# A change to a kernel

A Trainium2 kernel in raw Bass. Each change is traced through the code before it is run; then its result is given, and at the end why.

## The inputs

From the reference program:

~~~python
D_MODEL = 1024
BATCH = 1
SEQ = 512
DEPTH = 1
N_META = 16
GRID_W = 64
Q_BLOCK = 128
HEAD_DIM = 64
ROPE_THETA = 10000.0
EPS = 1e-6
A_HEADS = 8
A_KV_HEADS = 2
A_GROUP = A_HEADS // A_KV_HEADS
A_WIDTH = A_HEADS * HEAD_DIM
A_KV_WIDTH = A_KV_HEADS * HEAD_DIM
B_HEADS = 4
B_VDIM = 2 * HEAD_DIM
B_WIDTH = B_HEADS * B_VDIM
MIX_WIDTH = A_WIDTH + B_WIDTH
IN_WIDTH = A_WIDTH + 2 * A_KV_WIDTH + 3 * B_WIDTH
D_FF = -(-8 * D_MODEL // (3 * 256)) * 256
MLA_HEADS = 8
MLA_Q_RANK = 384
MLA_KV_RANK = 256
MLA_NOPE_DIM = 64
MLA_ROPE_DIM = 32
MLA_V_DIM = 64
MLA_QK_DIM = MLA_NOPE_DIM + MLA_ROPE_DIM
FOX_HEADS = 8
FOX_HEAD_DIM = 64
FOX_WIDTH = FOX_HEADS * FOX_HEAD_DIM
MIX_WIDTH_2 = MLA_HEADS * MLA_V_DIM + FOX_WIDTH
BLOCK_Q = 128
IN_SPLITS = (MLA_Q_RANK, MLA_KV_RANK, MLA_ROPE_DIM, FOX_WIDTH, FOX_WIDTH, FOX_WIDTH, FOX_HEADS)
IN_WIDTH_2 = sum(IN_SPLITS)
PEER_HEADS = 8
N_KEYS = 128
N_EXPERTS = N_KEYS * N_KEYS
PEER_QDIM = 256
PEER_HALF = PEER_QDIM // 2
def setup_inputs(seed=0):
    out = dict(first_inputs(seed))
    for name, value in second_inputs(seed + 1).items():
        if name != "x":
            out[name + "_2"] = value
    return out
def setup_inputs(seed=0):
    import zlib
    import numpy as np
    out = dict(_drawn_inputs(seed))
    spreads = {}
    factors = {'a_q_norm_g': 8.0,
     'a_k_norm_g': 8.0,
     'b_lambda_k1': 8.0,
     'b_lambda_q2': 8.0,
     'b_ada_2': 7.54,
     'norm1_g_2': 8.0,
     'mla_qa_g_2': 8.0,
     'mla_kva_g_2': 8.0,
     'w_uq_2': 2.899,
     'mla_q_g_2': 8.0,
     'mla_k_g_2': 8.0,
     'fox_q_g_2': 8.0,
     'fox_k_g_2': 8.0,
     'norm2_g_2': 8.0}
    for name, (base, spread) in spreads.items():
        noise = np.random.default_rng([zlib.crc32(name.encode()), seed]).standard_normal(out[name].shape)
        drawn = base * np.exp(spread * noise) if base else spread * noise
        out[name] = __import__('jax').numpy.asarray(drawn.astype(out[name].dtype))
    for name, factor in factors.items():
        out[name] = (out[name] * factor).astype(out[name].dtype)
    return out
~~~

## The kernel

This version passes the check below. Parts that the changes do not touch are left out, as marked.

~~~python
from contextlib import ExitStack
import numpy as np
import concourse.bass as bass
from concourse import mybir
ALU = mybir.AluOpType
ACT = mybir.ActivationFunctionType
F32 = mybir.dt.float32
F32R = mybir.dt.float32r
I32 = mybir.dt.int32
U32 = mybir.dt.uint32
AX = mybir.AxisListType
P = 128
D = 1024
KD = D // P
T = 4
META = 16
KEYS = T * P + META
HALF = KEYS // 2
FF = 2816
NF = FF // P
EPS = 1e-6
HD = 64
SCALE = HD ** -0.5
LAM_INIT = 0.2
MLA_QK = 96
MLA_SCALE = MLA_QK ** -0.5
QR, KVR = 384, 256
LAT = 680
HEADS2 = 16
PH, TOPK, NKEYS = 8, 16, 128
SLOTS = PH * TOPK
DT = T - 1
DN = DT * P
NE = NKEYS
AHEAD = 16
CHUNK = 8
NCH = P // CHUNK
UR, VR, GB, RW = 3, 3, 4, 3
NCAND = 16 + 15 * 8
FIRST_ROW, LAST_ROW = 4, 112
LOW = -3.0e38
MASK = -(2.0 ** 100)
CH = 2048
W_IN, W_OUT = 0, 9
W_GU = W_OUT + 4
W_DOWN = W_GU + NF
W_IN2 = W_DOWN + NF // 2
W_LAT = W_IN2 + 9
W_O2 = W_LAT + 3
W_PQ = W_O2 + 4
NCHUNK = W_PQ + 8
WR = 6
C_G1, C_GF, C_N1, C_N2, C_BADA, C_QA, C_KVA, NCOL = 0, 8, 16, 24, 32, 80, 83, 85
K_ID, K_TRIU, K_MASK, K_ONES, K_IOTA, K_FREQ, NCONST = 0, 128, 256, 384, 512, 528, 544
RA_ROPE, RA_SUB, RA_LAM, NRA = 0, 512, 640, 896
RB_C, RB_MQ, RB_MK, RB_FQ, RB_FK, RB_BF, NRB = 0, 1024, 1120, 1216, 1280, 1344, 1352
TWO_PI = 2.0 * np.pi
# ... lines 58 to 60 left out
ROUND = 1.5 * 2.0 ** 23
PI_F = 3.1415925
def build(nc, wst, wada, x_in, meta_in, cols_in, rowsa_in, rowsb_in, rope_in, const_in, pos_in,
          subk_in, peer_u, peer_v, out):
    ctx = ExitStack()
    with ctx:
        def sb(name, shape, dt=F32):
            return ctx.enter_context(nc.sbuf_tensor(name, shape, dt))
        def sem(name):
            return ctx.enter_context(nc.semaphore(name))
        def cut(arena, at, *dims):
            n = int(np.prod(dims))
            v = arena[:, at:at + n]
            if len(dims) == 2:
                return v.rearrange("p (a b) -> p a b", a=dims[0])
            if len(dims) == 3:
                return v.rearrange("p (a b c) -> p a b c", a=dims[0], b=dims[1])
            return v
        def over(ap, n):
            return ap.unsqueeze(len(ap.shape)).broadcast_to([*ap.shape, n])
        def each(ap, n):
            return ap.unsqueeze(1).broadcast_to([ap.shape[0], n, *ap.shape[1:]])
        ps = ctx.enter_context(nc.psum_tensor("ps", [P, 8, 512], F32))
        x = sb("x", [P, T, D])
        big_at = -(-nc.sbuf_base // 32) * 32
        big = sb("big", [P, WR * CH + 4224])
        r2 = sb("r2", [P, 17312])
        r2_at = big_at + 4 * (WR * CH + 4224)
        assert nc.sbuf_base == r2_at + 4 * 17312
        r1 = sb("r1", [P, 11360])
# ... lines 91 to 101 left out
        pos = sb("pos", [P, T], I32)
        ident = const[:, K_ID:K_ID + P]
        triu = const[:, K_TRIU:K_TRIU + P]
        maskt = const[:, K_MASK:K_MASK + P]
        ones = const[:, K_ONES:K_ONES + P]
        iota = const[:, K_IOTA:K_IOTA + 16]
        freq = const[:, K_FREQ:K_FREQ + 16]
        ring = cut(big, 0, WR, CH)
        hT = cut(big, WR * CH, KD, KEYS)
        qz = cut(r1, 0, 16, 512)
        kTa = cut(r1, 8192, 2, KEYS)
# ... lines 113 to 140 left out
        gbc = cut(r2, 6144, KD, P)
        def halves(name, byte, n):
            return nc.alloc_sbuf_tensor_at(name, [P, n], F32R, offset=byte)
        w_hi_f = halves("w_hi", r2_at + 4 * 8192, 2 * CH)
        w_lo_f = halves("w_lo", big_at, WR * CH)
        h_hi_f = halves("h_hi", big_at + 4 * WR * CH, KD * KEYS)
        h_lo_f = halves("h_lo", r2_at + 4 * 13216, KD * 512)
        mid_f = halves("mid", r2_at + 4 * 4096, 2 * CH)
        mid_hi, mid_lo = cut(mid_f, 0, 2, CH), cut(mid_f, 0, KD, 512)
        a_hi_f = halves("a_hi", big_at + 4 * WR * CH, 2 * D)
        a_lo_f = halves("a_lo", big_at + 4 * (WR * CH + 2 * D), 2 * D)
        a_hi, a_lo = cut(a_hi_f, 0, 2, 2, 512), cut(a_lo_f, 0, 2, 2, 512)
        h2_lo_f = halves("h2_lo", r2_at, KD * 512)
        w2_hi_f = halves("w2_hi", big_at + 4 * (WR * CH + 4224 + 17312), 2 * CH)
        h2_lo, w2_hi = cut(h2_lo_f, 0, KD, 512), cut(w2_hi_f, 0, 2, CH)
        o2_hi = cut(h2_lo_f, 0, 2, CH)
        h2_full = cut(r2, 0, KD, 512)
        w_hi, w_lo = cut(w_hi_f, 0, 2, CH), cut(w_lo_f, 0, WR, CH)
        h_hi, h_lo = cut(h_hi_f, 0, KD, KEYS), cut(h_lo_f, 0, KD, 512)
        h_full = cut(r2, 13216, KD, 512)
        kT_mla = cut(r1, 0, 8, 512)
        kT_fox = cut(r1, 4096, 8, 512)
        v_fox = cut(r1, 8192, T, 512)
        qT_mla = cut(r2, 0, 8, 512)
        qT_fox = cut(r2, 4096, 8, 512)
        v_mla = cut(r2, 8192, T, 512)
        lat = cut(r2, 10240, T, LAT)
        qktok = [[cut(r2, at, 8, MLA_QK), cut(r2, at + 768, 8, MLA_QK)] for at in (12960, 14496)]
        ftok = cut(r2, 14496, 4, 4, P)
        lat_junk = cut(r2, 12960, QR)
        fsq = cut(r2, 16544, 256)
        fraw = cut(r2, 16800, 2, 256)
        mixed2 = cut(r2, 10240, T, D)
        latn = cut(big, WR * CH, 640)
        latT = cut(big, WR * CH + 640, 2, 5 * P)
        msq = cut(big, WR * CH + 1920, 2, 8, MLA_QK)
        rp = cut(big, WR * CH + 3456, 4, 8, 16)
        prob2 = cut(big, WR * CH, 4, 512)
        probT2 = cut(big, WR * CH + 2048, 2, 512)
        trig = cut(r1, 10240, 5, T * 16)
        fst = cut(r1, 10560, 3, 16, 4)
        mst = cut(r1, 10752, 3, T, 16)
        logf = cut(r1, 10944, 3, 32)
        fcum = cut(r1, 11040, 2, T, 8)
        lst = cut(r1, 11104, 3, 8)
        sst2 = sst
        qpT = cut(r1, 0, 4, 512)
        subk = cut(r1, 2048, 16, P)
        sc = cut(r2, 0, T * 2048)
        scf = cut(r2, 0, T, 2048)
        h2 = cut(r2, 8192, D)
        xn4 = cut(r2, 14336, 2, D)
        gtmp = cut(r1, 10240, 2, 256)
        keys = cut(r1, 10752, NKEYS)
        r1_at = big_at + 4 * (WR * CH + 4224 + 17312)
        hd_hi = cut(halves("hd_hi", r1_at + 4 * 4096, KD * DN), 0, KD, DN)
        hd_lo = cut(halves("hd_lo", r1_at + 4 * (4096 + KD * DN), KD * DN), 0, KD, DN)
        uraw = cut(r2, 9216, UR, D)
        uT_hi = cut(halves("uT_hi", r2_at + 4 * (9216 + UR * D), D), 0, 2, KD // 2, P)
        uT_lo = cut(halves("uT_lo", r2_at + 4 * (10240 + UR * D), D), 0, 2, KD // 2, P)
        act_ring = cut(r2, 0, AHEAD, DN)
        topv = cut(r2, 14336, 2, TOPK)
        spare = cut(r2, 14368, 2, P)
        cand = cut(r2, 14624, 2, NCAND)
        bestv = cut(r2, 14896, TOPK)
        topi = cut(r2, 14912, T, 2 * SLOTS).bitcast(U32)
        besti = cut(r2, 15936, T, SLOTS).bitcast(U32)
        gate = cut(r2, 16448, T, SLOTS)
        gst = cut(r2, 16960, 2, T * PH)
        stage = cut(big, 0, NKEYS, P)
        one1 = cut(r1, 0, 2, CHUNK, P)
        one2 = cut(r1, 2 * CHUNK * P, 2, CHUNK, P)
        slotT = [gates[:, 0, 0:384], gates[:, 0, 384:768], r1[:, 10240:10624]]
        hot = cut(big, 0, SLOTS, TOPK)
# ... lines 215 to 220 left out
        w_of = cut(big, 4096, 2, DN)
        ew_lo = cut(halves("ew_lo", big_at + 4 * 4096, 2 * DN), 0, 2, DN)
        ew_hi = cut(halves("ew_hi", big_at + 4 * (4096 + 2 * DN), 2 * DN), 0, 2, DN)
        v_hi = cut(halves("v_hi", big_at + 4 * 5632, 2 * D), 0, 2, D)
        vraw = cut(r1, 0, VR, D)
        v_lo = cut(halves("v_lo", r1_at, VR * D), 0, VR, D)
        urows = [cut(big, 8192 + D * i, D) for i in range(RW)]
        vrows = [cut(big, 8192 + D * (RW + i), D) for i in range(RW)]
# ... lines 229 to 240 left out
        gd = nc.dram_tensor("gd", (DT, P, NKEYS * P), F32).ap()
# ... lines 242 to 254 left out
        LAM_EXP, C_EXP, LOG, SINES = 1, 2, 3, 4
        LAM_SUMS, LOGITS, LOG_GATES, ANGLES, GATE_SUMS = 1, 2, 3, 4, 5
# ... lines 257 to 265 left out
        ada_used, gbc_ready, gate_acc, gate_ev = (
            sem(n) for n in ("ada_used", "gbc_ready", "gate_acc", "gate_ev"))
        p2_acc, p2_ev = sem("p2_acc"), sem("p2_ev")
        fx_red, fx_rms, fx_tok, fx_tr, fx_ev = (sem(n) for n in ("fx_red", "fx_rms", "fx_tok", "fx_tr", "fx_ev"))
        fc_acc = sem("fc_acc")
        la_rms, la_n, la_tr, la_T, la_acc, la_ev = (
            sem(n) for n in ("la_rms", "la_n", "la_tr", "la_T", "la_acc", "la_ev"))
        mq_red, mq_rms, mq_tok, mq_tr, mq_ev = (sem(n) for n in ("mq_red", "mq_rms", "mq_tok", "mq_tr", "mq_ev"))
        s2_ready, max2, exp2, pt2, pt2_done, av2, o2_done = (
            sem(n) for n in ("s2_ready", "max2", "exp2", "pt2", "pt2_done", "av2", "o2_done"))
        h2_tr, h2_ev, qp_acc, qp_ev, sk_acc, sk_ev = (
# ... lines 277 to 294 left out
        QK = sum(n < 7 for n, _ in pj_jobs)
        ln_base = [0, 5, 9, 13]
        def chunk(eng, c):
            eng.wait_ge(w_load[c % WR], 16 * (c // WR + 1))
        def high_of(c):
            if c < W_GU:
                return (mid_hi if c < W_OUT + 2 else w2_hi)[:, (c - W_OUT) % 2, :]
            if c < W_LAT:
                return (w_hi if c < W_IN2 else w2_hi)[:, (c - W_GU) % 2, :]
            return (w2_hi if c < W_O2 + 2 else o2_hi)[:, (c - W_O2) % 2, :]
        def split_no(c):
            return c - W_OUT + 1 - (W_O2 - W_LAT if c >= W_O2 else 0)
        def passes(w_parts, h_parts):
            (whi, wlo), (hhi, hlo) = w_parts, h_parts
            return ((whi, hhi), (wlo, hhi), (whi, hlo))
        gate_at = (NF - 5, NF - 3)
        def rows_of(t):
            return P if t < T else META
# ... lines 313 to 319 left out
        NPV = len(pv_jobs)
# ... lines 321 to 326 left out
        def row_step(n):
            return FIRST_ROW + n * (LAST_ROW - FIRST_ROW) // len(rows3)
        def rows_at(i):
            return [n for n in range(len(rows3)) if row_step(n) == i]
        dots_step = [row_step(rows3.index((0, 16 * h + 15))) for h in range(PH)]
        head_step = [max(3 * h, row_step(rows3.index((0, 16 * h))) - 10) for h in range(PH)]
        def tops_at(i):
            return [(h, part) for h in range(PH) for part in range(3) if i == head_step[h] + part]
        def stage_free(eng, t):
            if t:
                for q in range(4):
                    eng.wait_ge(g_out[q], 16 * t)
# ... lines 339 to 354 left out
            def load_u(j):
                if j >= UR:
                    sp.wait_ge(u_tr, 2 * (j - UR) + 2)
                sp.dma_start(uraw[:, j % UR, :], u_by_key[:, j, :]).then_inc(u_load[j % UR], 16)
            def load_v(i):
                if i >= VR:
                    sp.wait_ge(v_acc, i - VR + 1)
                sp.dma_start(vraw[:, i % VR, :], v_by_key[:, i, :]).then_inc(v_load[i % VR], 16)
            def store_gates(t):
                sp.wait_ge(g_ev, 2 * NCH * (t + 1))
                for q in range(4):
                    sp.dma_start(gd[t][:, 4096 * q:4096 * q + 4096], stage[:, 32 * q:32 * q + 32, :].rearrange("p e t -> p (e t)")
                                 ).then_inc(g_out[q], 16)
            def load_gates(b):
                if b % 8 == 0:
                    sp.wait_ge(g_out[b // 8], 16 * DT)
                if b >= 2:
                    sp.wait_ge(w_done, GB * (b - 1))
                sp.dma_start(gring[:, b % 2],
                             gd[:, :, GB * P * b:GB * P * b + GB * P].rearrange("t p n -> p t n")).then_inc(g_in[b % 2], 16)
# ... lines 375 to 405 left out
        def _(pool):
            pool.memset(qz, 0.0).then_inc(setup_pool, 1)
            def split(c):
                chunk(pool, c)
                pool.tensor_copy(high_of(c), ring[:, c % WR, :]).then_inc(w_hi_done, 1)
                pool.wait_ge(w_hi_done, split_no(c))
                pool.tensor_tensor(w_lo[:, c % WR, :], ring[:, c % WR, :], high_of(c).bitcast(F32),
                                   ALU.subtract).then_inc(w_lo_done, 1)
            pool.wait_ge(exp_done, 32)
            split(W_OUT)
            split(W_OUT + 1)
            pool.wait_ge(exp_done, 16 * (T - 1) + 8)
            split(W_OUT + 2)
            split(W_OUT + 3)
            pool.wait_ge(mixt_ev, T)
            for m in range(48):
                if m == 4:
                    pool.wait_ge(out_acc, 4 * T)
                    pool.dma_start(crow, rowsb_in[:, RB_C:RB_C + D].broadcast_to([P, D])).then_inc(crow_in_s, 16)
                if m >= 4:
                    pool.wait_ge(ada_used, m - 3)
                pool.dma_start(adar[:, m % 4, :], wada[m]).then_inc(ada_load[m % 4], 16)
            pool.wait_ge(gate_ev, 2)
            pool.wait_ge(ln_tr, 13)
            pool.memset(ftok, 0.0)
            pool.drain()
            pool.memset(ftok[:, 0:2, :, HD:HD + 1], 1.0)
            pool.memset(ftok[:, 2:4, :, HD + 1:HD + 2], 1.0)
            pool.drain().then_inc(setup_pool, 1)
            pool.wait_ge(exp2, HEADS2 * (T - 1) + 8)
            split(W_O2)
            split(W_O2 + 1)
            pool.wait_ge(w_used, W_PQ)
            pool.dma_start(subk, subk_in).then_inc(subk_in_s, 16)
            for q in range(2, 4):
                pool.wait_ge(g_out[q], 16 * DT)
            for kind, n in rows3:
                rows, got, done, table = ((urows, u_in, u_row, peer_u), (vrows, v_in, v_row, peer_v))[kind]
                if kind == 0 and n % TOPK == 0:
                    pool.wait_ge(idx_ready, n // TOPK + 1)
                if n >= RW:
                    pool.wait_ge(done, n - RW + 1)
                pool.indirect_dma_start(rows[n % RW], None, table, bass.IndirectOffsetOnAxis(ap=idx[:, n:n + 1], axis=0)
                                        ).then_inc(got[n % RW], 16)
        @block.scalar
        def _(act):
            act.dma_start(const[:], const_in).then_inc(const_in_s, 16)
            act.dma_start(cols[:], cols_in).then_inc(const_in_s, 16)
            act.dma_start(xmeta[0:META, :], meta_in).then_inc(x_in_s[4], 16)
            act.dma_start(ropec, rope_in).then_inc(rope_in_s, 16)
            act.dma_start(ropeg, rowsa_in[:, 0:512].broadcast_to([P, 512])).then_inc(rope_in_s, 16)
            act.dma_start(rowsa[:], rowsa_in[:, 512:NRA].broadcast_to([P, NRA - 512])).then_inc(rope_in_s, 16)
            act.dma_start(rowsb[:], rowsb_in[:, D:NRB].broadcast_to([P, NRB - D])).then_inc(rowsb_in_s, 16)
            act.dma_start(pos[:], pos_in).then_inc(rowsb_in_s, 16)
            def norm(layer, tiles, junk):
                for t in tiles:
                    o, n = ln_base[layer] + t, rows_of(t)
                    if layer == 0:
                        act.wait_ge(x_in_s[t], 16)
                        if t == 0:
                            act.wait_ge(setup_dve, 1)
                    elif layer == 2:
                        act.wait_ge(down_add, 2 * (t + 1))
                    else:
                        act.wait_ge(out_add, 16 * (layer // 3) + 4 * (t + 1))
# ... lines 471 to 479 left out
            def pj_sqrt(j):
                n, t = pj_jobs[j]
                r = rows_of(t)
                act.wait_ge(pj_red, j + 1)
                act.activation(qst[0:r, j % 4, 1, :], qst[0:r, j % 4, 0, :], ACT.Sqrt,
                               bias=eps[0:r, :]).then_inc(pj_rms, 1)
            def pj_evac(j):
# ... lines 487 to 492 left out
                if n in (0, 1, 3, 4):
                    h = 4 * n if n < 2 else 8 + 4 * (n - 3)
                    act.activation(qz[0:64, h:h + 4:2, s:s + P], b[0:64], ACT.Copy)
                    act.activation(qz[64:P, h + 1:h + 4:2, s:s + P], b[64:P], ACT.Copy).then_inc(pj_ev, 1)
                elif n == 2:
                    act.activation(kTa[:, :, s:s + r], b[:, :, 0:r], ACT.Copy).then_inc(pj_ev, 1)
                else:
                    act.activation(kTb[:, 2 * (n - 5):2 * (n - 5) + 2, s:s + r], b[:, :, 0:r],
                                   ACT.Copy).then_inc(pj_ev, 1)
            for j, (n, t) in enumerate(pj_jobs):
                r = rows_of(t)
                act.wait_ge(pj_acc, j + 1)
                b = ps[0:r, 4 + j % 4, 0:256]
                if n < 7:
# ... lines 507 to 512 left out
                    if n == 2:
                        act.activation(va[0:r, t, :], b[:, P:256], ACT.Copy)
                    act.activation(raw[0:r, j % 3, 0:w], b[:, 0:w], ACT.Copy)
                else:
                    act.activation(vb[0:r, t, (n - 7) * 256:(n - 6) * 256], b, ACT.Copy)
                act.drain().then_inc(pj_raw, 1)
                if 1 <= j <= QK:
# ... lines 520 to 524 left out
            def high_part(c):
                chunk(act, c)
                if W_GU + 2 <= c < W_LAT:
                    act.wait_ge(w_used, c - 1 if c < W_IN2 else max(c - 1, W_IN2))
                act.activation(high_of(c), ring[:, c % WR, :], ACT.Copy).then_inc(w_hi_done, 1)
            def softmax(s):
                act.wait_ge(max_ready, s + 1)
                if s >= 4:
                    act.wait_ge(pt_ready, pv_of[s - 4] + 1)
                act.activation(prob[:, s % 4, :].rearrange("p (a b) -> p a b", a=2),
                               ps[:, 2 * (s % 2):2 * (s % 2) + 2, 0:HALF], ACT.Exp, scale=SCALE,
                               bias=sst[:, 1, s:s + 1], accum_out=sst[:, 2, s:s + 1])
                act.drain().then_inc(exp_done, 1)
            def prob_evac(p):
                act.wait_ge(pt_ready, p + 1)
                if p >= 2:
                    act.wait_ge(av_ready, p - 1)
                act.activation(probT[:, p % 2, 0:512], ps[:, 4 + p % 2, :], ACT.Copy).then_inc(pta_done, 1)
            for i in range(NPV + 1):
                if i < NPV:
# ... lines 545 to 553 left out
            def mix_and_norm(first, layer, junk):
                for t in range(T + 1):
                    if t < T:
                        act.wait_ge(mixt_tr, first + t + 1)
                        act.activation(h_hi[:, :, t * P:(t + 1) * P],
                                       ps[:, 0:2, :].rearrange("p a (b n) -> p (a b) n", n=P),
                                       ACT.Copy).then_inc(mixt_ev, 1)
                    if t == 0 and first:
                        act.wait_ge(w_lo_done, split_no(W_O2 + 1))
# ... lines 563 to 567 left out
            def high_act(g):
                if g >= 2:
                    act.wait_ge(w_used, W_DOWN + g - 1)
                act.activation(a_hi[:, g % 2], aT[:, 2 * g:2 * g + 2, :], ACT.Copy).then_inc(a_hi_done, 1)
            high_part(W_GU)
            high_part(W_GU + 1)
            act.wait_ge(crow_in_s, 16)
            act.activation(ctmp, crow, ACT.Exp, scale=-1.0, bias=zero[:]).then_inc(once_act, 1)
            for f in range(NF):
# ... lines 577 to 583 left out
                for g in range(2):
                    if f == gate_at[g] + 1:
                        act.wait_ge(gate_acc, g + 1)
                        act.activation(gates[:, g, :].rearrange("p (a b) -> p a b", a=2),
                                       ps[:, 4 + 2 * g:6 + 2 * g, :], ACT.Copy).then_inc(gate_ev, 1)
            high_act(1)
            for g in range(2, NF // 2):
# ... lines 591 to 596 left out
            def fx_sqrt(k):
                act.wait_ge(fx_red, k + 1)
                act.activation(fst[:, 1, k, :], fst[:, 0, k, :], ACT.Sqrt, bias=eps[:]).then_inc(fx_rms, 1)
            def fx_evac(k):
                n, t = 3 + k // T, k % T
                dst = qT_fox if n < 5 else kT_fox
                h = 4 * ((n - 3) % 2)
                act.wait_ge(fx_tr, k + 1)
                act.activation(dst[:, h:h + 4, t * P:(t + 1) * P],
                               ps[:, k % 4, :].rearrange("p (a n) -> p a n", a=4), ACT.Copy).then_inc(fx_ev, 1)
            def latent_squares(t):
                for i, (at, n) in enumerate(((0, QR), (QR, KVR))):
                    act.drain()
                    act.activation(lat_junk[:, 0:n], lat[:, t, at:at + n], ACT.Square, scale=n ** -0.5, bias=zero[:],
                                   accum_out=lst[:, 0, 2 * t + i:2 * t + i + 1])
                if t == T - 1:
                    act.drain()
                    act.activation(lst[:, 1, :], lst[:, 0, :], ACT.Sqrt, bias=eps[:]).then_inc(la_rms, 1)
            for j in range(9 * T):
                n, t = j // T, j % T
                k = j - 3 * T
                act.wait_ge(p2_acc, j + 1)
                if t == 0 and 1 <= n < 8:
                    high_part(W_IN2 + n + 1)
                b = ps[:, 4 + j % 4, 0:256]
                if n < 3:
                    first = 256 * ((n + 2) % 3)
                    w = min(256, LAT - first)
                    act.activation(lat[:, t, first:first + w], b[:, 0:w], ACT.Copy)
                elif n < 7:
                    if k >= 1:
                        act.wait_ge(fx_red, k)
                    if k >= 2:
                        act.wait_ge(fx_tok, k - 1)
                    act.activation(fsq, b, ACT.Square, scale=1 / 8, bias=zero[:])
                    act.activation(fraw[:, k % 2, :], b, ACT.Copy)
                else:
                    act.activation(v_fox[:, t, 256 * (n - 7):256 * (n - 6)], b, ACT.Copy)
                act.drain().then_inc(p2_ev, 1)
                if n == 1 and t == T - 1:
                    act.wait_ge(once_dve, ANGLES)
                    act.activation(trig[:, 0:2, :], trig[:, 2:4, :], ACT.Sin, bias=zero[:]).then_inc(once_act, 1)
                if n == 0 and t == T - 1:
                    act.wait_ge(once_dve, LOGITS)
                    act.activation(logf[:, 1, :], logf[:, 1, :], ACT.Exp, bias=zero[:])
                    act.drain()
                    act.activation(logf[:, 1, :], logf[:, 1, :], ACT.Ln, bias=ones[:, 0:1]).then_inc(once_act, 1)
                if 16 <= k < 20:
                    latent_squares(k - 16)
                if 1 <= k <= 16:
                    fx_sqrt(k - 1)
                if 3 <= k < 19:
                    fx_evac(k - 3)
            def latent_evac(t):
                for g in range(4):
                    dst = qT_mla if g < 2 else kT_mla
                    act.wait_ge(mq_tr, 4 * t + g + 1)
                    act.activation(dst[0:MLA_QK, 4 * (g % 2):4 * (g % 2) + 4, t * P:(t + 1) * P],
                                   ps[0:MLA_QK, 6 + g % 2, :].rearrange("p (a n) -> p a n", a=4),
                                   ACT.Copy).then_inc(mq_ev, 1)
            for t in range(T):
                qtok, ktok = qktok[t % 2]
                act.wait_ge(la_acc, t + 1)
                if t == 0:
                    act.wait_ge(p2_acc, 9 * T)
                if t >= 2:
                    act.wait_ge(mq_tr, 4 * (t - 1))
                if t >= 1:
                    act.wait_ge(mq_red, t)
                if t == 0:
                    act.wait_ge(fx_tr, 16)
                act.activation(qtok, ps[:, 2:4, 0:384].rearrange("p a (b n) -> p a b n", n=MLA_QK), ACT.Copy)
                kv = ps[:, 4:6, :].rearrange("p a (b n) -> p (a b) n", n=P)
                act.activation(ktok[:, :, 0:64], kv[:, :, 0:64], ACT.Copy)
                act.activation(v_mla[:, t, :].rearrange("p (h n) -> p h n", h=8), kv[:, :, 64:P], ACT.Copy)
                act.activation(ktok[:, :, 64:96], each(lat[:, t, 640:672], 8), ACT.Copy)
                act.drain()
                act.activation(msq[:, 0], qtok, ACT.Square, bias=zero[:])
                act.activation(msq[:, 1], ktok, ACT.Square, bias=zero[:])
                act.drain().then_inc(la_ev, 1)
                if t:
                    latent_evac(t - 1)
                act.wait_ge(mq_red, t + 1)
                act.activation(mst[:, 1, t, :], mst[:, 0, t, :], ACT.Sqrt, bias=eps[:],
                               scale=1 / MLA_QK).then_inc(mq_rms, 1)
            latent_evac(T - 1)
            for i in range(T * HEADS2 + 1):
# ... lines 684 to 692 left out
                if i >= 1:
# ... lines 694 to 697 left out
                    n = (u // HEADS2 + 1) * P
                    act.activation(probT2[:, u % 2, 0:n], ps[:, 2 + u % 2, 0:n], ACT.Copy).then_inc(pt2_done, 1)
            mix_and_norm(T, 3, xn4)
            act.wait_ge(h2_tr, 1)
            act.activation(h2.rearrange("p (a b) -> p a b", a=2), ps[:, 4:6, :], ACT.Copy).then_inc(h2_ev, 1)
            def u_high(s):
                act.wait_ge(u_tr, s + 1)
                if s >= 2:
                    act.wait_ge(a_acc, s - 1)
                act.activation(uT_hi[:, s % 2], ps[:, 1, :].rearrange("p (k n) -> p k n", k=KD // 2), ACT.Copy
                               ).then_inc(u_hi_done, 1)
            def v_high(i):
                act.wait_ge(v_load[i % VR], 16 * (i // VR + 1))
                if i >= 2:
                    act.wait_ge(v_acc, i - 1)
                act.activation(v_hi[:, i % 2, :], vraw[:, i % VR, :], ACT.Copy).then_inc(v_hi_done, 1)
            def w_high(i):
                act.wait_ge(w_done, i + 1)
                if i >= 2:
                    act.wait_ge(v_acc, i - 1)
                act.activation(ew_hi[:, i % 2, :], w_of[:, i % 2, :], ACT.Copy).then_inc(ew_hi_done, 1)
            def gelu(j):
                act.wait_ge(a_acc, 2 * j + 2)
                if j >= AHEAD:
                    act.wait_ge(w_done, j - AHEAD + 1)
                act.activation(act_ring[:, j % AHEAD, :], ps[:, 0, 0:DN], ACT.Gelu_apprx_tanh,
                               bias=zero[:]).then_inc(a_ready, 1)
            for c in range(17):
                if c < 16:
                    act.wait_ge(qp_acc, c + 1)
                    if c >= 4:
                        act.wait_ge(sk_acc, c - 3)
                    act.activation(qpT[:, c % 4, :], ps[:, c % 4, :], ACT.Copy).then_inc(qp_ev, 1)
                if c >= 1:
                    act.wait_ge(sk_acc, c)
                    act.activation(scf[:, :, (c - 1) * P:c * P],
                                   ps[:, 4 + (c - 1) % 4, :].rearrange("p (t n) -> p t n", t=T),
                                   ACT.Copy).then_inc(sk_ev, 1)
            def slots_evac(t):
                act.wait_ge(slot_tr, t + 1)
                act.activation(slotT[t], ps[:, 2 + t % 2, 0:384], ACT.Copy).then_inc(slot_ready, 1)
            for s in range(3):
                u_high(s)
# ... lines 741 to 749 left out
            for t in range(DT):
                stage_free(act, t)
                for c in range(NCH):
                    for half in range(2):
# ... lines 754 to 756 left out
                        act.activation(stage[:, :, at:at + 4].rearrange("p e t -> p t e"),
                                       ps[:, 4 + n % 4, :].rearrange("p (t e) -> p t e", t=4), ACT.Copy).then_inc(g_ev, 1)
                    if c % 4 == 3:
                        j = 2 + 4 * t + c // 4
# ... lines 761 to 770 left out
            def gate_exp3(h):
                act.wait_ge(top3, h + 1)
                g = gate[:, DT, TOPK * h:TOPK * h + TOPK]
                act.activation(g, g, ACT.Exp, bias=zero[:]).then_inc(gate3, 1)
            def gelu3(h):
                act.wait_ge(dots_done, h + 1)
                d = dots[:, TOPK * h:TOPK * h + TOPK]
                act.activation(d, d, ACT.Gelu_apprx_tanh, bias=zero[:]).then_inc(gelu_done, 1)
# ... lines 779 to 795 left out
        def _(v):
# ... lines 797 to 799 left out
            def norm(layer, tiles, buf):
                tiles = list(tiles)
                def scaled(t):
                    o, n = ln_base[layer] + t, rows_of(t)
                    v.wait_ge(ln_rms, o + 1)
                    v.reciprocal(lnst[0:n, 2, o:o + 1], lnst[0:n, 1, o:o + 1])
                    v.drain()
                    src = xmeta[0:n, :] if t == T else x[:, t, :]
                    v.tensor_scalar(buf[0:n, t % 2, :], src, lnst[0:n, 2, o:o + 1], None, ALU.mult).then_inc(ln_xn, 1)
                def evac(t):
                    o, n = ln_base[layer] + t, rows_of(t)
# ... lines 811 to 835 left out
            def norm_all(layer, tiles, buf):
                scaled, evac = norm(layer, tiles, buf)
                for t in tiles:
                    scaled(t)
                    if t:
                        evac(t - 1)
                evac(tiles[-1])
# ... lines 843 to 850 left out
            def pj_reduce(j):
                n, t = pj_jobs[j]
                r, hh = rows_of(t), 2 if n == 2 else 4
                v.wait_ge(pj_raw, j + 1)
                v.tensor_reduce(qst[0:r, j % 4, 0, 0:hh],
                                sqb[0:r, j % 2, 0:64 * hh].rearrange("p (h d) -> p h d", h=hh), AX.X, ALU.add)
                if hh == 2:
                    v.memset(qst[0:r, j % 4, 0, 2:4], 1.0)
                v.drain().then_inc(pj_red, 1)
# ... lines 860 to 906 left out
            def low_part(c):
                v.wait_ge(w_hi_done, split_no(c))
                v.tensor_tensor(w_lo[:, c % WR, :], ring[:, c % WR, :], high_of(c).bitcast(F32),
                                ALU.subtract).then_inc(w_lo_done, 1)
            def mixed_low(first, t, low):
                v.wait_ge(mixt_ev, first + t + 1)
                at = slice(t * P, (t + 1) * P)
                v.tensor_tensor(low[:, :, at], ps[:, 0:2, :].rearrange("p a (b n) -> p (a b) n", n=P),
                                h_hi[:, :, at].bitcast(F32), ALU.subtract).then_inc(mixt_lo, 1)
            def score_max(s):
                v.wait_ge(s_ready, s + 1)
                v.tensor_reduce(sst[:, 0, s:s + 1], ps[:, 2 * (s % 2):2 * (s % 2) + 2, 0:HALF], AX.XY, ALU.max)
                v.drain()
                v.tensor_scalar(sst[:, 1, s:s + 1], sst[:, 0, s:s + 1], -SCALE, None, ALU.mult).then_inc(max_ready, 1)
            def finish_probs(i):
                t, s, n, h = pv_jobs[i]
# ... lines 923 to 933 left out
            def meta_probs(i):
                v.wait_ge(pt_ready, i + 1)
                if i >= 2:
                    v.wait_ge(av_ready, i - 1)
                v.tensor_copy(probT[0:META, i % 2, 512:640], ps[0:META, 6 + i % 2, 0:P]).then_inc(ptb_done, 1)
            def head_out(i):
                t, s, n, h = pv_jobs[i]
                v.wait_ge(av_ready, i + 1)
                o = P
                if n == 1:
                    o += 64 * (h // 4)
                    v.tensor_scalar(mixed[:, t, 64 * h:64 * h + 64], ps[:, 6 + i % 2, o:o + 64], sst[:, 3, s:s + 1], None,
                                    ALU.mult).then_inc(o_done, 1)
                else:
                    at = 512 + P * h
                    v.tensor_scalar(mixed[:, t, at:at + P], ps[:, 6 + i % 2, o:o + P], sst[:, 3, s:s + 1], None,
                                    ALU.mult).then_inc(o_done, 1)
# ... lines 951 to 979 left out
            def low_act(g):
                v.wait_ge(a_hi_done, g + 1)
                v.tensor_tensor(a_lo[:, g % 2], aT[:, 2 * g:2 * g + 2, :], a_hi[:, g % 2].bitcast(F32),
                                ALU.subtract).then_inc(a_lo_done, 1)
# ... lines 984 to 1004 left out
            def modulation(m):
                v.wait_ge(ada_load[m % 4], 16 * (m // 4 + 1))
                v.tensor_tensor_reduce(out=adar[:, m % 4, :], in0=adar[:, m % 4, :], in1=crow, scale=1.0, scalar=0.0,
                                       op0=ALU.mult, op1=ALU.add, accum_out=mod[:, m:m + 1])
                v.drain().then_inc(ada_used, 1)
# ... lines 1010 to 1091 left out
            for k in range(17):
# ... lines 1093 to 1099 left out
                if k >= 1:
# ... lines 1101 to 1119 left out
                    v.drain().then_inc(fx_tok, 1)
            v.wait_ge(p2_acc, 9 * T)
            v.wait_ge(la_rms, 1)
            v.reciprocal(lst[:, 2, :], lst[:, 1, :])
# ... lines 1124 to 1169 left out
            for i in range(T * HEADS2 + 2):
                if i < T * HEADS2:
                    t, h = i // HEADS2, i % HEADS2
                    v.wait_ge(s2_ready, i + 1)
                    v.tensor_reduce(sst2[:, 0, i:i + 1], ps[:, i % 2, 0:(t + 1) * P], AX.X, ALU.max)
                    v.drain()
                    v.tensor_scalar(sst2[:, 1, i:i + 1], sst2[:, 0, i:i + 1], -MLA_SCALE if h < 8 else -SCALE, None,
                                    ALU.mult).then_inc(max2, 1)
                if i >= 2:
# ... lines 1179 to 1185 left out
                    v.tensor_scalar(mixed2[:, t, 64 * h:64 * h + 64], ps[:, 4 + u % 2, o:o + 64], sst2[:, 3, u:u + 1],
                                    None, ALU.mult).then_inc(o2_done, 1)
            scaled, evac = norm(3, range(T), xn4)
            mixed_low(T, 0, mid_lo)
# ... lines 1190 to 1243 left out
            def pair_ranks(pairs, raw, both, carry):
                v.tensor_scalar(raw[:, 0, :], pairs, 3, None, ALU.logical_shift_right)
                v.tensor_scalar(raw[:, 1, :], pairs, 7, None, ALU.bitwise_and)
                v.drain()
                v.tensor_copy(both, raw)
                v.drain()
                v.tensor_scalar(carry, both[:, 0, :], 1.0, 8.0, ALU.is_equal, ALU.mult)
                v.drain()
                v.tensor_scalar(both[:, 0, :], both[:, 0, :], 1.0, 0.0, ALU.subtract, ALU.max)
                v.tensor_tensor(both[:, 1, :], both[:, 1, :], carry, ALU.add)
                v.drain()
# ... lines 1255 to 1273 left out
            def u_low(s):
                v.wait_ge(u_hi_done, s + 1)
                v.tensor_tensor(uT_lo[:, s % 2], ps[:, 1, :].rearrange("p (k n) -> p k n", k=KD // 2),
                                uT_hi[:, s % 2].bitcast(F32), ALU.subtract).then_inc(u_lo_done, 1)
            def v_low(i):
                v.wait_ge(v_hi_done, i + 1)
                v.tensor_tensor(v_lo[:, i % VR, :], vraw[:, i % VR, :], v_hi[:, i % 2, :].bitcast(F32),
                                ALU.subtract).then_inc(v_lo_done, 1)
            def w_mul(i):
                b = i // GB
                if i % GB == 0:
                    v.wait_ge(g_in[b % 2], 16 * (b // 2 + 1))
                v.wait_ge(a_ready, i + 1)
                if i >= 2:
                    v.wait_ge(v_acc, i - 1)
                v.tensor_tensor(w_of[:, i % 2, :].rearrange("p (t n) -> p t n", t=DT), gring[:, b % 2, :, P * (i % GB):P * (i % GB) + P],
                                act_ring[:, i % AHEAD, :].rearrange("p (t n) -> p t n", t=DT), ALU.mult).then_inc(w_done, 1)
            def w_low(i):
                v.wait_ge(ew_hi_done, i + 1)
                v.tensor_tensor(ew_lo[:, i % 2, :], w_of[:, i % 2, :], ew_hi[:, i % 2, :].bitcast(F32),
                                ALU.subtract).then_inc(ew_lo_done, 1)
# ... lines 1295 to 1308 left out
            for t in range(DT):
                v.wait_ge(slot_ready, t + 1)
                for c in range(NCH):
# ... lines 1312 to 1314 left out
                    v.tensor_tensor(one1[:, n % 2], each(keys, CHUNK), over(slotT[t][:, CHUNK * c:CHUNK * c + CHUNK], NKEYS),
                                    ALU.is_equal).then_inc(one1_ready, 1)
                    for k in range(CHUNK):
                        at = CHUNK * c + k
# ... lines 1319 to 1345 left out
            def weights3(h):
                at = slice(TOPK * h, TOPK * h + TOPK)
                s = DT * PH + h
                v.wait_ge(gate3, h + 1)
                v.tensor_reduce(gst[:, 0, s:s + 1], gate[:, DT, at], AX.X, ALU.add)
                v.drain()
                v.reciprocal(gst[:, 1, s:s + 1], gst[:, 0, s:s + 1])
                v.drain()
                v.wait_ge(gelu_done, h + 1)
                v.scalar_tensor_tensor(out=wts[:, at], in0=dots[:, at], scalar=gst[:, 1, s:s + 1], in1=gate[:, DT, at],
                                       op0=ALU.mult, op1=ALU.mult)
                v.drain()
            def dot_row(n):
                v.wait_ge(u_in[n % RW], 16 * (n // RW + 1))
                v.tensor_tensor_reduce(out=urows[n % RW], in0=urows[n % RW], in1=h2, scale=1.0, scalar=0.0, op0=ALU.mult,
                                       op1=ALU.add, accum_out=dots[:, n:n + 1]).then_inc(u_row, 1)
                if n % TOPK == TOPK - 1:
                    v.drain().then_inc(dots_done, 1)
            def add_row(n):
                if n % TOPK == 0:
                    weights3(n // TOPK)
                v.wait_ge(v_in[n % RW], 16 * (n // RW + 1))
                v.drain()
                v.scalar_tensor_tensor(out=yacc[:, n % 2, :], in0=vrows[n % RW], scalar=wts[:, n:n + 1], in1=yacc[:, n % 2, :],
                                       op0=ALU.mult, op1=ALU.add).then_inc(v_row, 1)
            def row3(n):
                kind, k = rows3[n]
                if kind == 0:
                    dot_row(k)
                else:
                    add_row(k)
            def finish3():
                v.drain()
                v.tensor_tensor(yacc[:, 0, :], yacc[:, 0, :], yacc[:, 1, :], ALU.add)
                v.drain()
                v.tensor_tensor(yacc[:, 0, :], yacc[:, 0, :], gates[:, 1, :], ALU.mult)
                v.drain()
                v.tensor_tensor(x[:, DT, :], x[:, DT, :], yacc[:, 0, :], ALU.add).then_inc(y_ready, 1)
# ... lines 1384 to 1422 left out
        def _(pe):
# ... lines 1424 to 1441 left out
            def linear(c, t, bank, r=P, w=256):
                wt = ring[:, c % WR, :].rearrange("p (k n) -> p k n", k=KD)
                for k in range(KD):
                    mm = pe.matmul(ps[0:r, bank, 0:w], hT[:, k, t * P:t * P + r], wt[:, k, 0:w],
                                   start=(k == 0), stop=(k == KD - 1))
                return mm
            def pj_transposes(j):
                n, t = pj_jobs[j]
                r = rows_of(t)
                pe.wait_ge(pj_tok, j + 1)
                if j >= 4:
                    pe.wait_ge(pj_ev, j - 3)
                for c in range(2):
                    mm = pe.transpose(ps[:, j % 4, P * c:P * c + r], tok[0:r, j % 3, P * c:P * c + P], ident[0:r, 0:r])
                mm.then_inc(pj_tr, 1)
# ... lines 1457 to 1469 left out
            def scores(s):
                t, l = s // 16, s % 16
                head = l
                kT = kTa[:, l // 4, :] if l < 8 else kTb[:, (l - 8) // 2, :]
                if s >= 2:
                    pe.wait_ge(exp_done, s - 1)
                for a in range(2):
                    mm = pe.matmul(ps[:, 2 * (s % 2) + a, 0:HALF], qz[:, head, t * P:(t + 1) * P],
                                   kT[:, a * HALF:(a + 1) * HALF], start=True, stop=True)
                mm.then_inc(s_ready, 1)
# ... lines 1480 to 1493 left out
            def values(i):
                t, s, n, h = pv_jobs[i]
                pe.wait_ge(pta_done, i + 1)
                pe.wait_ge(ptb_done, i + 1)
                if i >= 2:
                    pe.wait_ge(o_done, i - 1)
                for k in range(T + 1):
                    r = rows_of(k)
                    vals = va[0:r, k, :] if n == 1 else vb[0:r, k, P * h:P * h + P]
                    mm = pe.matmul(ps[:, 6 + i % 2, P:2 * P], probT[0:r, i % 2, P * k:P * k + P],
                                   vals, start=(k == 0), stop=(k == T))
                mm.then_inc(av_ready, 1)
# ... lines 1506 to 1514 left out
            def linear_split(c, t, bank, low):
                w_parts = [w.rearrange("p (k n) -> p k n", k=KD) for w in (high_of(c), w_lo[:, c % WR, :])]
                for k in range(KD):
                    for i, (w, h) in enumerate(passes(w_parts, (h_hi, low))):
                        mm = pe.matmul(ps[:, bank, 0:256], h[:, k, t * P:(t + 1) * P], w[:, k, :],
                                       start=(k == 0 and i == 0), stop=(k == KD - 1 and i == 2))
                return mm
            def mixed_linear(src, first, c0, layer, buf, low, ready):
                def transposes(t):
                    ready(t)
                    if t:
                        pe.wait_ge(mixt_ev, first + t)
                        pe.wait_ge(mixt_lo, first + t)
                    for k in range(KD):
                        mm = pe.transpose(ps[:, k // 4, P * (k % 4):P * (k % 4) + P], src[:, t, P * k:P * k + P], ident)
                    mm.then_inc(mixt_tr, 1)
# ... lines 1531 to 1587 left out
            def fx_transposes(k):
                pe.wait_ge(fx_tok, k + 1)
                if k >= 4:
                    pe.wait_ge(fx_ev, k - 3)
                buf = ftok[:, 2 * (k >= 8) + k % 2]
                for c in range(4):
                    mm = pe.transpose(ps[:, k % 4, P * c:P * c + P], buf[:, c, :], ident)
                mm.then_inc(fx_tr, 1)
            for j in range(9 * T):
# ... lines 1597 to 1603 left out
                mm = linear_split(c, t, 4 + j % 4, h2_lo)
                mm.then_inc(p2_acc, 1)
                if t == T - 1:
                    pe.drain().then_inc(w_used, 1)
# ... lines 1608 to 1626 left out
            def latent_out(t):
                for g in range(4):
                    buf = qktok[t % 2][g // 2]
                    pe.wait_ge(mq_tok, 2 * t + g // 2 + 1)
                    if 4 * t + g >= 2:
                        pe.wait_ge(mq_ev, 4 * t + g - 1)
                    for c in range(4):
                        mm = pe.transpose(ps[0:MLA_QK, 6 + g % 2, P * c:P * c + P], buf[:, 4 * (g % 2) + c, :], ident)
                    mm.then_inc(mq_tr, 1)
            for t in range(T):
                pe.wait_ge(la_n, t + 1)
                for k in range(5):
                    bank, at = (0, P * k) if k < 3 else (1, P * (k - 3))
                    mm = pe.transpose(ps[:, bank, at:at + P], latn[:, P * k:P * k + P], ident)
                mm.then_inc(la_tr, 1)
                pe.wait_ge(la_T, t + 1)
                if t:
                    pe.wait_ge(la_ev, t)
                lT = latT[:, t % 2, :].rearrange("p (a n) -> p a n", a=5)
                for half in range(2):
                    for k in range(3):
                        pe.matmul(ps[:, 2 + half, 0:384], lT[:, k, :], uq[k][:, 384 * half:384 * half + 384],
                                  start=(k == 0), stop=(k == 2))
                for half in range(2):
                    for k in range(2):
                        mm = pe.matmul(ps[:, 4 + half, :], lT[:, 3 + k, :], ukv[:, k, 512 * half:512 * half + 512],
                                       start=(k == 0), stop=(k == 1))
                mm.then_inc(la_acc, 1)
                if t:
                    latent_out(t - 1)
            latent_out(T - 1)
            pe.drain().then_inc(w_used, 3)
            pe.wait_ge(mq_ev, 4 * T)
            NU = T * HEADS2
            for i in range(NU + 2):
                if i < NU:
                    t, h = i // HEADS2, i % HEADS2
                    if i >= 2:
                        pe.wait_ge(exp2, i - 1)
                    n = (t + 1) * P
                    q = qT_mla[0:MLA_QK, h, t * P:n] if h < 8 else qT_fox[:, h - 8, t * P:n]
                    kk = kT_mla[0:MLA_QK, h, 0:n] if h < 8 else kT_fox[:, h - 8, 0:n]
                    pe.matmul(ps[:, i % 2, 0:n], q, kk, start=True, stop=False)
                    pe.matmul(ps[:, i % 2, t * P:n], ident, maskt, start=False, stop=True).then_inc(s2_ready, 1)
                if 1 <= i <= NU:
                    u = i - 1
                    pe.wait_ge(exp2, u + 1)
                    if u >= 2:
                        pe.wait_ge(pt2_done, u - 1)
                    for k in range(u // HEADS2 + 1):
                        mm = pe.transpose(ps[:, 2 + u % 2, P * k:P * k + P], prob2[:, u % 4, P * k:P * k + P], ident)
                    mm.then_inc(pt2, 1)
                if i >= 2:
                    u = i - 2
                    t, h = u // HEADS2, u % HEADS2
                    pe.wait_ge(pt2_done, u + 1)
                    if u >= 2:
                        pe.wait_ge(o2_done, u - 1)
                    for k in range(t + 1):
                        vv, hh = (v_mla, h) if h < 8 else (v_fox, h - 8)
                        mm = pe.matmul(ps[:, 4 + u % 2, 0:P], probT2[:, u % 2, P * k:P * k + P],
                                       vv[:, k, P * (hh // 2):P * (hh // 2) + P], start=(k == 0), stop=(k == t))
                    mm.then_inc(av2, 1)
            mixed_linear(mixed2, T, W_O2, 3, xn4, mid_lo, lambda t: pe.wait_ge(o2_done, NU))
            pe.wait_ge(ln_hT, 17)
            pe.wait_ge(out_add, 8 * T)
            for k in range(KD):
                mm = pe.transpose(ps[:, 4 + k // 4, P * (k % 4):P * (k % 4) + P], hT[:, k, DT * P:T * P], ident)
            mm.then_inc(h2_tr, 1)
            pe.wait_ge(subk_in_s, 16)
            for c in range(17):
                if c < 16:
                    w = W_PQ + c // 2
                    chunk(pe, w)
# ... lines 1701 to 1709 left out
                if c >= 1:
# ... lines 1711 to 1715 left out
                    for t in range(T):
                        mm = pe.matmul(ps[:, 4 + q % 4, P * t:P * t + P], qpT[:, q % 4, t * P:(t + 1) * P], subk[:, q, :],
                                       start=True, stop=True)
                    mm.then_inc(sk_acc, 1)
            def u_transposes(s):
                if s >= 2 * NE:
                    return
                j, half = s // 2, s % 2
                if half == 0:
                    pe.wait_ge(u_load[j % UR], 16 * (j // UR + 1))
                if s:
                    pe.wait_ge(u_lo_done, s)
                for k in range(KD // 2):
                    at = P * (KD // 2 * half + k)
                    mm = pe.transpose(ps[:, 1, P * k:P * k + P], uraw[:, j % UR, at:at + P], ident)
                mm.then_inc(u_tr, 1)
            def hidden(s):
                j, half = s // 2, s % 2
                pe.wait_ge(u_lo_done, s + 1)
                if half == 0 and j:
                    pe.wait_ge(a_ready, j)
                for k in range(KD // 2):
                    for i, (w, h) in enumerate(passes((uT_hi[:, s % 2], uT_lo[:, s % 2]), (hd_hi, hd_lo))):
                        mm = pe.matmul(ps[:, 0, 0:DN], w[:, k, :], h[:, KD // 2 * half + k, :],
                                       start=(half == 0 and k == 0 and i == 0), stop=(half == 1 and k == KD // 2 - 1 and i == 2))
                mm.then_inc(a_acc, 1)
            def experts_in(j):
                for half in range(2):
                    u_transposes(2 * j + half + 1)
                    hidden(2 * j + half)
            def experts_out(i, tiles):
                pe.wait_ge(v_lo_done, i + 1)
                pe.wait_ge(ew_lo_done, i + 1)
                for t in tiles:
                    for half in range(2):
                        for n, (vv, w) in enumerate(passes((v_hi[:, i % 2], v_lo[:, i % VR]), (ew_hi[:, i % 2], ew_lo[:, i % 2]))):
                            mm = pe.matmul(ps[:, 2 + 2 * t + half, :], w[:, P * t:P * t + P], vv[:, 512 * half:512 * half + 512],
                                           start=(i == 0 and n == 0), stop=(i == NE - 1 and n == 2))
                if tiles[-1] == DT - 1:
                    mm.then_inc(v_acc, 1)
            def slot_transposes(t):
                pe.wait_ge(picks_ready, t + 1)
                if t >= 2:
                    pe.wait_ge(slot_ready, t - 1)
                for k, src in enumerate((picks[:, t, 0, :], picks[:, t, 1, :], gate[:, t, :])):
                    mm = pe.transpose(ps[:, 2 + t % 2, P * k:P * k + P], src, ident)
                mm.then_inc(slot_tr, 1)
            pe.wait_ge(qp_ev, 16)
            pe.wait_ge(sk_ev, 16)
            pe.wait_ge(hd_ready, DT)
            pe.matmul(ps[:, 2, 0:NKEYS], ones, triu, start=True, stop=True).then_inc(keys_acc, 1)
            u_transposes(0)
            experts_in(0)
# ... lines 1769 to 1799 left out
def _chunks(w, np):
    k, n = w.shape
    w = np.pad(w, ((0, 0), (0, -n % 256)))
    return w.reshape(k // P, P, -1, 256).transpose(2, 1, 0, 3).reshape(-1, P, CH)
def kernel(**inputs):
# ... lines 1805 to 1822 left out
    def by_partition(v):
        return v.reshape(-1, P).T
# ... lines 1825 to 1863 left out
    args = {n: nc.dram_tensor(n, a.shape, _mybir.dt.from_np(a.dtype), kind="ExternalInput").ap()
            for n, a in arrays.items()}
    out = nc.dram_tensor("out", (T, P, D), F32, kind="ExternalOutput").ap()
# ... lines 1867 to 1870 left out
~~~

## The check

Each version is built for the chip and then run in the instruction-level simulator with its race detector on. The run must end, and the outputs must be finite and agree with the reference within bounds. A version can fail by a data race, a semaphore race, a deadlock, NaN or inf, wrong values, a read of memory that it has not written, or a refusal by the build. The simulator fills memory that was never written with NaN and refuses most reads of bytes that still belong to an earlier tile.

## Change 1, to the kernel above

~~~diff
--- before.py
+++ after.py
@@ -437,6 +437,9 @@
             split(W_O2 + 1)
             pool.wait_ge(w_used, W_PQ)
             pool.dma_start(subk, subk_in).then_inc(subk_in_s, 16)
+            pool.tensor_scalar(one2[:, 0, 0, 0:16], one1[:, 0, 0, 0:16], 3.0, None, ALU.is_equal)
+            pool.drain()
+            pool.tensor_tensor(one2[:, 0, 1, 0:16], one2[:, 0, 0, 0:16], one1[:, 0, 1, 0:16], ALU.mult)
             for q in range(2, 4):
                 pool.wait_ge(g_out[q], 16 * DT)
             for kind, n in rows3:
~~~

### Trace

1. Inventory. The single hunk is in the Pool program, after `pool.dma_start(subk, subk_in).then_inc(subk_in_s, 16)`. It adds a `tensor_scalar` reading `one1[:, 0, 0, 0:16]` and writing `one2[:, 0, 0, 0:16]`, then a `pool.drain()`, then a `tensor_tensor` reading `one2[:, 0, 0, 0:16]` and `one1[:, 0, 1, 0:16]` and writing `one2[:, 0, 1, 0:16]`. No semaphore, wait, PSUM bank or allocation changes. Every operand is a slice of `r1`.

2. Addresses. `one1 = cut(r1, 0, 2, CHUNK, P)` with CHUNK = 8 and P = 128 covers r1 columns 0 to 2047. `one2 = cut(r1, 2 * CHUNK * P, ...)` starts at 2048 and ends at 4095. The new slices are therefore:
 - `one1[:, 0, 0, 0:16]` is columns 0..15.
 - `one1[:, 0, 1, 0:16]` is columns 128..143.
 - `one2[:, 0, 0, 0:16]` is columns 2048..2063.
 - `one2[:, 0, 1, 0:16]` is columns 2176..2191.

 All are in bounds, on 128 partitions.

3. Other names on those bytes. `subk = cut(r1, 2048, 16, P)` covers 2048..4095, the same range as `one2`. `qpT = cut(r1, 0, 4, 512)` covers 0..2047, the same range as `one1`. So the new writes fall in `subk[:, 0, 0:16]` and `subk[:, 1, 0:16]`, and the new reads fall in `qpT[:, 0, 0:16]` and `qpT[:, 0, 128:144]`.

4. Are the operands legal and written? They are SBUF float32, with no PSUM operand on Pool, and the shapes agree at [128, 16]. Columns 0..15 and 128..143 were filled on all partitions by `pool.memset(qz, 0.0)`, since `qz` covers r1 0..8191, so the read does not meet unwritten memory. Nothing here points to a refusal.

5. Does Pool wait for the `subk` load before writing inside it? Pool's order is `pool.wait_ge(w_used, W_PQ)` (W_PQ = 62), the DMA start, then at once the `tensor_scalar`. The DMA adds 16 to `subk_in_s` when its data has landed, and the only printed wait on that semaphore is `pe.wait_ge(subk_in_s, 16)`, on the tensor engine. Pool has none. The Trainium skill's page on DMA states that data is known to have landed only once the full completion count has arrived; issuing the DMA from the same queue does not bring that. So the DMA write to columns 2048..2063 and Pool's write to the same columns are unordered. This is two writers on the same bytes with no edge.

6. Is the read side ordered? The score loop on the tensor engine passes `pe.wait_ge(subk_in_s, 16)` and multiplies with `subk[:, q, :]` for q = 0, 1, up to 15. Pool's writes touch q = 0 and q = 1. After the new instructions Pool's next lines are `pool.wait_ge(g_out[q], 16 * DT)`; nothing is incremented to release the tensor engine after Pool's writes. So Pool's writes also race those matmul reads. If they land after the DMA, the key columns are replaced by zeros or products.

7. Are the `one1` reads ordered with `qpT`? The scalar engine writes `qpT[:, c % 4, :]` for c = 0, 4, 8, 12 in slot 0, columns 0..511. Its waits are `qp_acc` and `sk_acc`, both from the tensor engine. The first printed dependency on `subk_in_s` precedes the loop, but it follows the DMA only, not Pool's instructions. Once the DMA completes, the scalar engine may write `qpT[:, 0, :]` while Pool still reads columns 0..15. This is a second unordered pair, timing-dependent as to what value is seen.

8. Is the chain between the two new instructions closed? The `tensor_tensor` reads `one2[:, 0, 0, 0:16]` after a `drain`; both also touch each partition within its own Q7 core, since core k serves its own 16 partitions. That edge holds.

9. Deadlock and counts: no wait or increment was added, so `w_used`, `subk_in_s` and `g_out` counts are unchanged. Pool is delayed only by the added instructions. The omitted part of `mixed_linear` matters only for when `w_used` reaches 62; that precedes the DMA and cannot order it with what follows.

10. Weighing. The overlap in step 5 is met first: the write starts right behind the issue of the DMA into the same bytes, on every schedule without an ordering wait. Steps 6 and 7 add further unordered pairs, and wrong scores would be a later consequence. The forecast is a data race reported between the `subk` load and Pool's write through `one2`.

Verdict before the run: it fails with a data race (chance of passing: 2 in 100).

### Result

The version read memory that it had not written, or went out of bounds.

~~~text
RuntimeError: Attempt to read data for sbuf tensor r1 (id: 9) accessed memory that's potentially conflicting with
  - w2_hi_57 (line 143, 
~~~

## Trying a fix

The message, cut after `line 143, `, refuses a read through `r1` of bytes held by `w2_hi_57`. `w2_hi` starts at `r1_at` and spans 2 * CH = 4096 columns. `split(W_O2)` rewrites its columns 0 to 2047 after `memset(qz, 0.0)`; Pool's added `tensor_scalar` then reads `one1` columns 0 to 15 without waiting for a `qpT` write to reclaim them. The second new operation reads columns 128 to 143. The first write also overlaps the `subk` load without a wait. A repair needs `r1`-owned inputs and exclusive output bytes. Directly after the memset, both hold: inputs are zero, and 0 == 3.0 and the product give zero, the value `qz` needs. Later placement would need edges against `subk`, `qpT`, the one-hot buffers and `vraw`.

~~~diff
--- before.py
+++ after.py
@@ -405,5 +405,10 @@
         @block.gpsimd
         def _(pool):
-            pool.memset(qz, 0.0).then_inc(setup_pool, 1)
+            pool.memset(qz, 0.0)
+            pool.drain()
+            pool.tensor_scalar(one2[:, 0, 0, 0:16], one1[:, 0, 0, 0:16], 3.0, None, ALU.is_equal)
+            pool.drain()
+            pool.tensor_tensor(one2[:, 0, 1, 0:16], one2[:, 0, 0, 0:16], one1[:, 0, 1, 0:16], ALU.mult)
+            pool.drain().then_inc(setup_pool, 1)
             def split(c):
                 chunk(pool, c)
@@ -438,7 +443,4 @@
             pool.wait_ge(w_used, W_PQ)
             pool.dma_start(subk, subk_in).then_inc(subk_in_s, 16)
-            pool.tensor_scalar(one2[:, 0, 0, 0:16], one1[:, 0, 0, 0:16], 3.0, None, ALU.is_equal)
-            pool.drain()
-            pool.tensor_tensor(one2[:, 0, 1, 0:16], one2[:, 0, 0, 0:16], one1[:, 0, 1, 0:16], ALU.mult)
             for q in range(2, 4):
                 pool.wait_ge(g_out[q], 16 * DT)
~~~

The inputs are now freshly written through `r1`, before `w2_hi` is used, and drains order memset, comparison and product. All outputs are zero, so `qz` stays as the later code expects. `setup_pool` still rises once here, now after all three operations, so consumers guarded by it remain guarded. No count or allocation grows, and the late overlap with `subk` and `qpT` disappears. The remaining risk is an omitted consumer of `qz` that lacks the likely `setup_pool` wait. Chance of passing: 95 in 100.

The patched version passed the check.

The run confirms the patch as a whole on the simulator; it was not run on a chip. It cures the fault: the comparison and the product run on bytes that the memset has just zeroed through `r1`, and leave zeros in `qz`. Given up are their place behind the `subk` load and any result but zero. That every user of `qz` waits on `setup_pool` rests on left-out lines. The passing run reports no race there. No other printed place needs mending.

## Why change 1 failed

The deciding rule is the check's: most reads of bytes that still belong to an earlier tile are refused, this one among them. Before the change, the printed lines showed no such read: the Scalar engine fills `qpT` under the name `r1` before the score products read it, and the `subk` load rewrites its own bytes. On a chip the read would return whatever is there, old weights unless a `qpT` copy came first, and the unordered writes into `subk` could still corrupt keys.

The trace in hindsight. The forecast was right that the version fails, but wrong about how. Step 4 closed the read with `pool.memset(qz, 0.0)`, assuming that the first writer of columns 0..15 was still their owner. Step 3 listed only `subk` and `qpT` for those bytes and missed `w2_hi`. The address in `w2_hi_f`, the same as `r1_at`, and the two `split` calls just above the insertion show the later owner.

Step 10 ranked the write race first, although the same `tensor_scalar` reads `one1` before it writes `one2`.

The unordered pairs of step 5, for columns 2048..2063, and of step 6 are sound: for step 5, Pool has no wait on `subk_in_s` before its first write, and the Trainium skill's DMA page says that only the full completion count shows the data landed; for step 6, nothing is incremented to release the tensor engine after Pool's writes. Step 7's pair is unordered as well. The failing run stopped on the read, so it shows none of them. The patched version has none of the three, because the added instructions now run at the start of the Pool program, before the `subk` load.

To carry over. When an added instruction reads a slice of an arena that is also allocated at fixed addresses under other tensor names, find the last writer of those bytes before the read, and under which name, not just whether some writer exists.
